# A change to a kernel

A Trainium2 kernel in Tile. Each change is traced through the code before it is run; then its result is given, and at the end why.

## The inputs

From the reference program:

~~~python
D_MODEL = 1024
BATCH = 1
SEQ = 256
DEPTH = 1
MEM_LEN = 256
SSD_HEADS = 16
SSD_HEAD_DIM = 64
SSD_INNER = SSD_HEADS * SSD_HEAD_DIM
SSD_GROUPS = 4
SSD_STATE = 128
SSD_CONV = 4
SSD_CHUNK = 128
SSD_XBC = SSD_INNER + 2 * SSD_GROUPS * SSD_STATE
ATT_HEADS = 16
ATT_HEAD_DIM = 64
ATT_WIDTH = ATT_HEADS * ATT_HEAD_DIM
KV_RANK = 256
IDX_HEADS = 16
IDX_DIM = 64
TOPK_MAX = 256
Q_BLOCK = 128
MEM_HEADS = 4
MEM_HEAD_DIM = D_MODEL // MEM_HEADS
D_FF = 2816
ALPHA = (2.0 * DEPTH) ** 0.25
BETA = (8.0 * DEPTH) ** -0.25
LN_EPS = 1e-5
RMS_EPS = 1e-6
IN_SPLITS = (D_MODEL, D_MODEL, SSD_INNER, SSD_XBC, SSD_HEADS,
             ATT_WIDTH, KV_RANK, IDX_HEADS * IDX_DIM, IDX_DIM, IDX_HEADS)
D_IN = 2 * D_MODEL + SSD_INNER + SSD_XBC + SSD_HEADS + ATT_WIDTH + KV_RANK + IDX_HEADS * IDX_DIM + IDX_DIM + IDX_HEADS
_first_inputs = first_inputs
_narrow_inputs = first_inputs
DEPTH_2 = 2
CHUNK = 64
N_A_LAYERS = DEPTH_2 // 2
N_B_LAYERS = DEPTH_2 - N_A_LAYERS
TOP_K = 2
def setup_inputs(seed=0):
    out = dict(first_inputs(seed))
    for name, value in second_inputs(seed + 1).items():
        if name != "x":
            out[name + "_2"] = value
    for name, value in third_inputs(seed + 2).items():
        if name != "x":
            out[name + "_3"] = value
    return out
def setup_inputs(seed=0):
    import zlib
    import numpy as np
    out = dict(_drawn_inputs(seed))
    spreads = {}
    factors = {'q_norm_a_3': 8.0,
     'k_norm_a_3': 8.0,
     'q_norm_b_3': 8.0,
     'k_norm_cmp_3': 8.0,
     'k_norm_sel_3': 8.0,
     'k_norm_win_3': 8.0,
     'cmp_pos_k_3': 8.0,
     'cmp_pos_v_3': 6.624}
    for name, (base, spread) in spreads.items():
        noise = np.random.default_rng([zlib.crc32(name.encode()), seed]).standard_normal(out[name].shape)
        drawn = base * np.exp(spread * noise) if base else spread * noise
        out[name] = jnp.asarray(drawn.astype(out[name].dtype))
    for name, factor in factors.items():
        out[name] = (out[name] * factor).astype(out[name].dtype)
    return out
~~~

## The kernel

This version passes the check below. Parts that the changes do not touch are left out, as marked.

~~~python
import math
from contextlib import ExitStack
from functools import partial
import numpy as np
import concourse.bass as bass
import concourse.tile as tile
from concourse import mybir
F32 = mybir.dt.float32
F32R = mybir.dt.float32r
I32 = mybir.dt.int32
U8 = mybir.dt.uint8
AF = mybir.ActivationFunctionType
OP = mybir.AluOpType
AX = mybir.AxisListType
PSUM = bass.MemoryType.PSUM
S = 256
D = 1024
NEG = -1e30
class K:
    def __init__(self, tc, ctx, inp):
        self.tc, self.nc, self.inp = tc, tc.nc, inp
        pool = lambda name, bufs, **kw: ctx.enter_context(tc.tile_pool(name=name, bufs=bufs, **kw))
        self.raw = pool("raw", 4)
        self.wh = pool("wh", 4)
        self.wl = pool("wl", 4)
        self.big = pool("big", 12)
        self.work = pool("work", 1)
        self.small = pool("small", 3)
        self.const = pool("const", 1)
        self.mm = pool("mm", 3, space=PSUM)
        self.ps = pool("ps", 5, space=PSUM)
# ... lines 32 to 38 stand in the diff
            t = self.const.tile(list(src.shape), F32, name="c_" + name)
            if queue is not None:
                queue.dma_start(t, src)
            else:
                self.load(t, src)
            self.consts[name] = t
        return self.consts[name]
    def u8(self, dtype=F32, name="u8"):
# ... lines 47 to 53 left out
    def w(self, kb, shape=None, dtype=F32, name="w"):
        t = self.work.tile([128, 256 * kb], dtype, name=name, tag=f"w{kb}", bufs={1: 7, 2: 4, 4: 5}[kb])
        if shape is None or len(shape) == 1:
            return t if shape is None else t[:, :shape[0]]
        names = "abcd"[:len(shape)]
        return t[:, :int(np.prod(shape))].rearrange(f"p ({' '.join(names)}) -> p {' '.join(names)}", **dict(zip(names, shape)))
    def bcast(self, src, n, name):
        t = self.w(1 if n <= 256 else 4, [n], F32, name)
        self.load(t, bass.AP(tensor=src.tensor, offset=src.offset, ap=[[0, 128], [1, n]]))
        return t
    def load(self, dst, src):
        if self.mark is None:
            self.nc.sync.dma_start(dst, src)
        else:
            with self.tc.issue_after(self.mark.ins):
                self.nc.sync.dma_start(dst, src)
    def split(self, H, L, src):
        self.nc.scalar.copy(H, src)
        self.nc.vector.tensor_tensor(L, src, H, op=OP.subtract)
# ... lines 73 to 78 stand in the diff
        for c0, m in segs:
            if callable(w):
                self.mark = w(rv[:, :, o:o + m], k0, g, c0, m)
            else:
# ... lines 83 to 97 stand in the diff
            f()
    def evacuate(self, todo):
        self.flush()
        self.pend = [f for f in [f() for f in todo] if callable(f)]
    @staticmethod
    def extent(blk):
        return (blk[0][0], sum(m for _, m in blk)) if isinstance(blk, list) else blk
    def linear(self, xs, w, cols, evac, tiles=2, rows=128):
        nc = self.nc
        kn = len(xs)
        for blk in cols:
            segs = blk if isinstance(blk, list) else [blk]
            n = sum(m for _, m in segs)
            sub = [(c, min(512, n - c)) for c in range(0, n, 512)]
            acc = [[self.mm.tile([128, 512], F32, name="mm") for _ in sub] for _ in range(tiles)]
            step = 8 if n <= 256 else min(4, 2048 // n)
            group = 8 if tiles == 2 else step
            starts = [0] + list(range(kn % group or group, kn, group))
            for k0, k1 in zip(starts, starts[1:] + [kn]):
                g = k1 - k0
                ws = []
                for j in range(0, g, step):
                    ws += self.weights(w, k0 + j, min(step, g - j), blk)
                for t in range(tiles):
                    for j in range(g):
                        h, l = (v[:, t, :rows] for v in xs[k0 + j])
                        first, last = k0 + j == 0, k0 + j == kn - 1
                        wh, wl = ws[j]
                        for i, (c, m) in enumerate(sub):
                            p = acc[t][i][:rows, :m]
                            nc.tensor.matmul(p, h, wh[:, c:c + m], start=first, stop=False)
                            nc.tensor.matmul(p, h, wl[:, c:c + m], start=False, stop=False)
                        for i, (c, m) in enumerate(sub):
                            nc.tensor.matmul(acc[t][i][:rows, :m], l, wh[:, c:c + m], start=False, stop=last)
            col = lambda i: segs[i][0] if len(segs) == len(sub) else segs[0][0] + sub[i][0]
            self.evacuate([partial(evac, t, col(i), sub[i][1], acc[t][i][:rows, :sub[i][1]]) for t in range(tiles) for i in range(len(sub))])
    def linear_t(self, xs, w, cols, evac, pairs=False):
        nc = self.nc
        kn = len(xs)
        for blk in cols:
            c0, n = self.extent(blk)
            m = n // 128
            acc = [self.mm.tile([128, 2, 256], F32, name="mm") for _ in range((m + 1) // 2)]
            for k0 in range(0, kn, 4):
                g = min(4, kn - k0)
                ws = self.weights(w, k0, g, blk)
                for i in range(m):
                    s = slice(i * 128, i * 128 + 128)
                    o = acc[i // 2][:, i % 2].rearrange("p (t n) -> p t n", t=2)
                    for j in range(g):
                        h, l = xs[k0 + j]
                        k = k0 + j
                        wh, wl = ws[j]
                        first = k == 0 and i % 2 == 0
                        nc.tensor.matmul(o, wh[:, s], h, start=first, stop=False, skip_group_check=True)
                        nc.tensor.matmul(o, wh[:, s], l, start=False, stop=False, skip_group_check=True)
                        nc.tensor.matmul(o, wl[:, s], h, start=False, stop=(k == kn - 1), skip_group_check=True)
            if pairs:
                self.evacuate([partial(evac, c0 + i * 256, acc[i]) for i in range(m // 2)])
            else:
                self.evacuate([partial(evac, c0 + i * 128, acc[i // 2][:, i % 2]) for i in range(m)])
# ... lines 159 to 161 left out
    def transpose_split(self, src, t, out, c0, n, pool=None):
        nc = self.nc
        ident = self.const_in("ident")
        for c in range(0, n, 4):
            m = min(4, n - c)
            p = (pool or self.ps).tile([128, 4, 128], F32, name="ps" if pool is None else "mm")
            for j in range(m):
                nc.tensor.transpose(p[:, j], src[:, (c + j) * 128:(c + j + 1) * 128], ident)
            a = c0 + c
            H, L = out
            self.split(H[:, t, a:a + m], L[:, t, a:a + m], p[:, :m])
    def split_tokens(self, x, n=8, pool=None):
        out = [(self.operand("xh"), self.operand("xl")) for _ in range((n + 7) // 8)]
        for t in range(2):
            for i, o in enumerate(out):
                m = min(8, n - 8 * i)
                self.transpose_split(x[:, t, i * 1024:i * 1024 + m * 128], t, o, 0, m, pool)
        return self.pairs(out, n)
# ... lines 180 to 182 left out
    def rstd(self, out, var, eps, scale=1.0):
        nc = self.nc
        r, n = var.shape
        v = self.small.tile([128, n], F32, name=f"var{n}")[:r]
        if scale == 1.0:
            nc.vector.tensor_scalar(v, var, eps, None, op0=OP.add)
        else:
            nc.vector.tensor_scalar(v, var, scale, eps, op0=OP.mult, op1=OP.add)
        nc.gpsimd.tensor_tensor(out, v, self.mhalf[:r].to_broadcast([r, n]) if n > 1 else self.mhalf[:r], op=OP.pow)
    def setup(self):
# ... lines 193 to 197 left out
        one = self.const.tile([128, 1], F32, name="ones")
        self.nc.gpsimd.memset(one, 1.0)
        self.ones = one.to_broadcast([128, 128])
        self.nc.scalar.copy(self.small.tile([128, 1], F32, name="first"), one)
# ... lines 202 to 206 left out
    def normalize(self, r, stats, eps, gb, out):
        nc = self.nc
        g, b = gb
        mv = self.small.tile([128, 2], F32, name="mv")
        nc.vector.bn_aggr(mv, stats)
        rs = self.small.tile([128, 1], F32, name="rs")
        self.rstd(rs, mv[:, 1:2], eps)
        for c in range(0, D, 512):
            o = slice(c, c + 512)
            nc.vector.scalar_tensor_tensor(r[:, o], r[:, o], mv[:, 0:1], g[:, o], op0=OP.subtract, op1=OP.mult)
            nc.vector.scalar_tensor_tensor(out[:, o], r[:, o], rs, b[:, o], op0=OP.mult, op1=OP.add)
# ... lines 218 to 229 left out
    def ffn(self, xs, w_in, w_out, hidden, make):
        nc = self.nc
        n = hidden // 128
        tiles = [(self.operand("hh"), self.operand("hl")) for _ in range((n + 7) // 8)]
        for c0 in range(0, hidden, 512):
            w = min(512, hidden - c0)
            sg = self.w(4, [2, 512], name="sg")
            def gate(t, c, m, p):
# ... lines 238 to 256 left out
    def silu(self, out, x, n, scale=None, half=0.5):
        nc = self.nc
        t = self.work.tile([128, 512], F32, name="tanh", bufs=2)[:, :n]
        nc.scalar.activation(t, x, AF.Tanh, scale=half)
# ... lines 261 to 267 left out
        nc.scalar.activation(out, x, AF.Tanh, scale=half)
# ... lines 269 to 288 left out
def attend64(k, t, q, key, addend, value, finish, more=None):
# ... lines 290 to 325 left out
def dsa(k, xs, sm, w_in, kv_norm_w, w_uk, w_uv):
# ... lines 327 to 347 left out
    for t in range(2):
        c = sm[:, t, 16:272]
        junk = k.w(1, name="junk")
        ss = k.small.tile([128, 1], F32, name="ss")
        nc.vector.scalar_tensor_tensor(junk, c, 1.0, c, op0=OP.mult, op1=OP.mult, accum_out=ss)
        rs = k.small.tile([128, 1], F32, name="rs")
        k.rstd(rs, ss, 1e-6, 1.0 / 256)
        nc.vector.scalar_tensor_tensor(c, c, rs, kvw, op0=OP.mult, op1=OP.mult)
# ... lines 356 to 379 left out
    later = k.const_in("spos")
# ... lines 381 to 445 left out
def ssd(k, sm, xc, sz, dt_bias, a_log, d_skip, norm_w):
    nc = k.nc
    ident, tri = k.const_in("ident"), k.const_in("tri")
    small = lambda name, shape=(2, 16): k.small.tile([128] + list(shape), F32, name=name, bufs=1)
    dtb, al, ds = small("dtb", (16,)), small("al", (16,)), small("ds", (16,))
    for t, src in ((dtb, dt_bias), (al, a_log), (ds, d_skip)):
        k.load(t, bass.AP(tensor=src.tensor, offset=src.offset, ap=[[0, 128], [1, 16]]))
    raw = small("raw")
# ... lines 454 to 532 left out
    nw = k.bcast(norm_w, D, "nw")
    for t in range(2):
        ss = k.small.tile([128, 4], F32, name="ss4")
        rs = k.small.tile([128, 4], F32, name="rs4")
        for g in range(4):
            o = slice(g * 256, g * 256 + 256)
            nc.vector.tensor_tensor(y[:, t, o], y[:, t, o], sz[:, t, o], op=OP.mult)
            junk = k.w(1, name="junk")
# ... lines 541 to 589 left out
        p = k.mm.tile([128, 2, 256], F32, name="mm")
# ... lines 591 to 609 left out
def hybrid_layer(k, x, a):
# ... lines 611 to 613 left out
    norm = lambda n: k.layer_norm_params(w(n + "_g"), w(n + "_b"))
# ... lines 615 to 618 left out
    xs = k.split_tokens(x1)
    w_in = w("w_in")
# ... lines 621 to 644 left out
    mv = k.tok("mv")
# ... lines 646 to 652 left out
    x3 = k.tok("x3")
    memory_xattn(k, k.split_tokens(x2), mkt, mv, w("w_mq"), w("w_mo"), k.residual_norm(x2, alpha, 1e-5, norm("ln3"), x3),
                 lambda: values(1536, 2048))
    x4 = k.tok("x4")
# ... lines 657 to 659 left out
def retention(k, xs, w_in, w_out, evac):
# ... lines 661 to 677 left out
    k.linear_t(xs, w_in, blocks(0, 1024), rotate(q), pairs=True)
    k.linear_t(xs, w_in, blocks(1024, 2048), rotate(kk), pairs=True)
# ... lines 680 to 689 left out
    def gated(t, c, n, g):
# ... lines 691 to 699 left out
        mv = k.small.tile([128, 2], F32, name="mv")
        rs = k.small.tile([128, 1], F32, name="rs")
        nc.vector.bn_stats(s, p)
        nc.vector.bn_aggr(mv, s)
        k.rstd(rs, mv[:, 1:2], 1e-5)
        y = k.w(2, [512], F32, "ry")
        nc.vector.tensor_scalar(y, p, mv[:, 0:1], rs, op0=OP.subtract, op1=OP.mult)
        nc.vector.tensor_tensor(y, y, sg, op=OP.mult)
        return lambda: k.transpose_split(y, t, ys[h // 2], h % 2 * 4, 4)
    k.linear(xs, w_in, blocks(4096, 6144), gated)
    k.flush()
    k.linear(k.pairs(ys, 16), w_out, blocks(0, 1024), evac)
def stick_breaking(k, xs, w_kv, w_q, w_out, evac):
    nc = k.nc
    rtri, sneg = (k.load_rows(k.inp["c_" + n], 1, n) for n in ("nrtri", "sneg"))
    spos = k.const_in("spos")
    kt, qt, v = k.act8(F32, "sk"), k.act8(F32, "sq"), k.tok("sv")
    values = lambda c0, c1: k.linear(xs, w_kv, blocks(c0, c1), lambda t, c, n, p: nc.scalar.copy(v[:, t, c - 1024:c - 1024 + n], p))
# ... lines 718 to 720 left out
    def evac_q(c, p):
        last[:] = [nc.scalar.activation(qt[:, c // 128], p, AF.Copy, scale=0.125)]
# ... lines 723 to 726 left out
    s0, s1 = slice(0, 128), slice(128, 256)
    es = [k.u8(F32, "sbe")[:, :4 * 384].rearrange("p (h n) -> p h n", n=384) for _ in range(4)]
    for h in range(16):
        o = slice(64 * (h % 2), 64 * (h % 2) + 64)
# ... lines 731 to 738 left out
        nc.scalar.activation(a, a, AF.Exp, scale=-1.0)
# ... lines 740 to 742 left out
        nc.vector.tensor_tensor(d, d, spos[:, None, :].to_broadcast([128, 2, 128]), op=OP.mult)
# ... lines 744 to 746 left out
        nc.vector.tensor_tensor(e[:, 128:384].rearrange("p (m n) -> p m n", m=2), p[:, 128:384].rearrange("p (m n) -> p m n", m=2),
                                sneg[:, None, :].to_broadcast([128, 2, 128]), op=OP.add)
# ... lines 749 to 751 left out
    for h0 in range(0, 16, 4):
        po = k.ps.tile([128, 2, 256], F32, name="ps")
        for h in range(h0, h0 + 4):
            o = slice(64 * (h % 2), 64 * (h % 2) + 64)
            e = es[h // 4][:, h % 4]
            po_h = po[o, (h - h0) // 2]
            hv = slice(h * 64, h * 64 + 64)
# ... lines 759 to 761 left out
        c = slice(h0 // 2, h0 // 2 + 2)
        k.split(ys[0][0][:, :, c], ys[0][1][:, :, c], po.rearrange("p c (t n) -> p t c n", t=2))
    k.linear(k.pairs(ys, 8), w_out, blocks(0, 1024), evac)
CAP = 96
CAPS = [96] * 5 + [64] * 3
PAIRS = [(0, 5), (1, 6), (2, 7), (3, 4)]
LEAD = 4
def expert(k, pool, xg, o, cap, w_in, w_out, hidden, evac, first=None, midway=None):
# ... lines 770 to 773 left out
    hs = [k.u8(F32, "eh")[:, :16 * cap].rearrange("p (c t) -> p c t", c=16) for _ in range(2)]
# ... lines 775 to 778 left out
    def accumulators():
        name = "mm" if pool is k.mm else "ps"
        return [pool.tile([128, 512], F32, name=name) for _ in range(groups)]
# ... lines 782 to 784 left out
        for c in range(m):
            nc.tensor.transpose(p[:, c], h[0:64, c * 128:c * 128 + 128], ident[0:64, 0:64])
        dst = hidden_units(c0 // 128, 2 * m)[:, :, g * 32:g * 32 + 32].rearrange("p (s c) t -> p c s t", s=2)
        nc.vector.tensor_copy(dst, p.rearrange("p c (s t) -> p c s t", s=2))
    pend = []
    def flush():
        for f in pend:
            f()
# ... lines 793 to 799 stand in the diff
    for c0 in starts:
        w = min(1024, hidden - c0)
        sub = w // 2
        acc = accumulators()
        per = 1024 // w
        for c in range(0, 8, per):
            raw = piece().rearrange("p (k g n) -> p k g n", k=per, g=2)
            for i in range(per):
                src = w_in[(c + i) * 128:(c + i) * 128 + 128].rearrange("p (g n) -> p g n", g=2)[:, :, c0:c0 + w]
                k.mark = nc.sync.dma_start(raw[:, i], src)
            for g in range(groups):
                for i in range(per):
                    for j in range(4):
                        nc.tensor.matmul(acc[g][32 * j:32 * j + 32, :sub], xg[:, c + i, o + 32 * g:o + 32 * g + 32],
                                         raw[:, i, j // 2, j % 2 * sub:j % 2 * sub + sub], start=(c + i == 0), stop=(c + i == 7),
                                         tile_position=(0, 32 * j), skip_group_check=True)
            if c + per == 2:
                flush()
            if c + per == 8:
                for g in range(groups):
                    h = k.wl.tile([128, 1024], F32, name="wl")[:, :512]
                    nc.scalar.activation(h[64:128, :sub], acc[g][0:64, :sub], AF.Silu)
                    nc.vector.tensor_tensor(h[0:64, :sub], h[64:128, :sub], acc[g][64:128, :sub], op=OP.mult)
                    pend.append(partial(turn, g, h, c0, sub))
# ... lines 824 to 827 left out
    for i in range(0, n, 2):
        raw = piece().rearrange("p (g n) -> p g n", g=2)
        k.mark = nc.sync.dma_start(raw, w_out[i * 128:i * 128 + 256].rearrange("(g p) n -> p g n", p=128))
        for g in range(groups):
            for j in range(4):
                c = i + j // 2
                nc.tensor.matmul(acc[g][32 * j:32 * j + 32], hidden_units(c)[:, 0, 32 * g:32 * g + 32],
                                 raw[:, j // 2, j % 2 * 512:j % 2 * 512 + 512], start=(i == 0), stop=(i == n - 2),
# ... lines 836 to 843 left out
def moe(k, x, xs, w_router, w_in, w_out, y, before_rest):
# ... lines 845 to 847 left out
    iota = k.load_rows(k.inp["c_iota"], 1, "iota")
    low = k.load_rows(k.inp["c_low"], 1, "low")
    hidden = w_out.shape[1]
    small = lambda name, shape=(2, 8), dtype=F32: k.small.tile([128] + list(shape), dtype, name=name, bufs=1)
    wr = k.w(1, [8, 8], F32, "wr")
    k.load(wr, w_router.rearrange("(c p) e -> p c e", p=128))
    wrh, wrl = k.w(1, [8, 8], F32R, "wrh"), k.w(1, [8, 8], F32R, "wrl")
    k.split(wrh, wrl, wr)
# ... lines 856 to 869 left out
    sel, gate = small("sel"), small("gate")
    a, b = k.w(1, [2, 8, 8], F32, "cmp"), k.w(1, [2, 8, 8], F32, "cmp")
    others = lg[:, :, None, :].to_broadcast([128, 2, 8, 8])
    own = lg[:, :, :, None].to_broadcast([128, 2, 8, 8])
    nc.vector.tensor_tensor(a, others, own, op=OP.is_gt)
    nc.vector.tensor_tensor(b, others, own, op=OP.is_equal)
    nc.vector.tensor_tensor(b, b, low.rearrange("p (a b) -> p a b", a=8)[:, None].to_broadcast([128, 2, 8, 8]), op=OP.mult)
# ... lines 877 to 881 left out
    nc.vector.tensor_tensor(gate, lg, mx[:, :, None].to_broadcast([128, 2, 8]), op=OP.subtract)
    nc.scalar.activation(gate, gate, AF.Exp)
    nc.vector.tensor_tensor(gate, gate, sel, op=OP.mult)
    nc.vector.tensor_reduce(ss, gate, axis=AX.X, op=OP.add)
    nc.vector.reciprocal(ss, ss)
    nc.vector.tensor_tensor(gate, gate, ss[:, :, None].to_broadcast([128, 2, 8]), op=OP.mult)
# ... lines 888 to 891 left out
    slot = small("slot")
    nc.vector.scalar_tensor_tensor(slot, sel, -1e4, p[:, 0:16].rearrange("p (t e) -> p t e", t=2), op0=OP.mult, op1=OP.add)
    nc.vector.tensor_scalar(slot, slot, 9999.0, None, op0=OP.add)
# ... lines 895 to 898 left out
    rows = lambda v: v[:, :, None].to_broadcast([128, 8, 8])
    cols = lambda v: v[:, None, :].to_broadcast([128, 8, 8])
# ... lines 901 to 905 left out
    nc.vector.tensor_tensor(a[:, 0], cols(length), rows(length), op=OP.is_gt)
    nc.vector.tensor_tensor(b[:, 0], cols(length), rows(length), op=OP.is_equal)
# ... lines 908 to 910 left out
    at = k.w(1, [8, 8], F32, "at")
    nc.vector.tensor_tensor(at, cols(rank), rows(eight), op=OP.is_equal)
    def ordered(name, v):
        a, out = square(), small(name)
        for t in range(2):
            nc.vector.tensor_tensor(a[:, t], at, cols(v[:, t]), op=OP.mult)
        nc.vector.tensor_reduce(out, a, axis=AX.X, op=OP.add)
        return out
    slots, gates = ordered("slots", slot), ordered("gates", gate)
    a = square()
    nc.vector.tensor_tensor(a[:, 0], at, cols(eight), op=OP.mult)
    number = small("number", (8,), I32)
    with nc.allow_low_precision("small whole numbers"):
        nc.vector.tensor_reduce(number, a[:, 0], axis=AX.X, op=OP.add)
    caps, beyond, over = small("caps", (8,)), small("beyond", (8,)), small("over", (1,))
    for i, cap in enumerate(CAPS):
        if i == 0:
            nc.vector.tensor_scalar(caps, at[:, 0], float(cap), None, op0=OP.mult)
        else:
# ... lines 930 to 938 stand in the diff
    for t in range(2):
        k.split(xt[0][:, t], xt[1][:, t], x[:, t])
    def pick(P, o, cap, col, off):
        for t in range(2):
            nc.vector.tensor_scalar(P[:, t, o:o + cap], iota[:, off:off + cap], col(t), None, op0=OP.is_equal)
    def gather(P, n):
        xg = k.u8(F32, "xg")[:, :8 * n].rearrange("p (c n) -> p c n", c=8)
        for c in range(0, 8, 2):
            p = k.ps.tile([128, 2, 256], F32, name="ps")
            for j in range(2):
                for i in range(2):
                    for t in range(2):
                        nc.tensor.matmul(p[:, j, :n], xt[i][:, t, (c + j) * 128:(c + j) * 128 + 128], P[:, t, :n],
                                         start=(i + j + t == 0), stop=(i + t == 2), skip_group_check=True)
            nc.scalar.copy(xg[:, c:c + 2], p[:, :, :n])
        return xg
    def back(P, o, cap):
        pt = k.w(1, [2, 128], F32R, "pback")
        p = k.ps.tile([128, 2, 128], F32, name="ps")
        for t in range(2):
            nc.tensor.transpose(p[:cap, t], P[:, t, o:o + cap].bitcast(F32), ident)
        nc.any.tensor_copy(pt[:cap], p[:cap])
        return pt
    def dense(P, w):
        def first(h):
            sg = k.w(4, [2, 512], F32, "sg")
            parts = [k.w(4, [2, 512], F32R, n) for n in ("dh", "dl")]
            def gate(t, c, m, p):
                nc.scalar.activation(sg[:, t], p, AF.Silu)
            def up(t, c, m, p):
                nc.vector.tensor_tensor(sg[:, t], sg[:, t], p, op=OP.mult)
                k.split(parts[0][:, t], parts[1][:, t], sg[:, t])
            k.linear(xs, w, [(0, 512)], gate)
            k.linear(xs, w, [(hidden, 512)], up)
            p = k.ps.tile([128, 4, CAP], F32, name="ps")
            for c in range(4):
                for i in range(2):
                    for t in range(2):
                        nc.tensor.matmul(p[:, c], parts[i][:, t, c * 128:c * 128 + 128], P[:, t, 0:CAP],
                                         start=(c + i + t == 0), stop=(i + t == 2), skip_group_check=True)
            nc.scalar.copy(h[:, 0:4], p)
        return first
    stats = small("mstats", (2, 2, 6))
    def run(pool, xg, o, cap, wi, wo, pt, g, last, first=None, midway=None):
        made = []
        def evac(i, p):
            if not made:
                made.append(k.w(4, [2, 512], F32, "res"))
            res = made[0]
            odd = k.wh.tile([128, 1024], F32, name="wh")[:, :512]
            nc.scalar.copy(odd[:64], p[64:128])
            for c in range(2):
                nc.vector.tensor_tensor(res[32 * i:32 * i + 32, c], odd[32 * c:32 * c + 32], p[32 * c:32 * c + 32], op=OP.add)
        yield from expert(k, pool, xg, o, cap, wi, wo, hidden, evac, first, midway)
        f = [v.tile([128, 1024], F32R, name=m).rearrange("p (c n) -> p c n", c=2) for v, m in ((k.wh, "wh"), (k.wl, "wl"))]
        k.split(f[0][:cap], f[1][:cap], made[0][:cap])
        for c in range(2):
            for t in range(2):
                q = k.ps.tile([128, 512], F32, name="ps")
                for i in range(2):
                    nc.tensor.matmul(q, pt[:cap, t], f[i][:cap, c], start=(i == 0), stop=(i == 1))
                o = slice(c * 512, c * 512 + 512)
                nc.vector.scalar_tensor_tensor(y[:, t, o], q, g(t), y[:, t, o], op0=OP.mult, op1=OP.add)
                if last:
                    nc.vector.bn_stats(stats[:, t, c], y[:, t, o])
    def pair(two):
        P = k.w(2, [2, sum(CAPS[r] for r in two)], F32R, "P")
        o = 0
        pts = []
        for r in two:
            pick(P, o, CAPS[r], lambda t: slots[:, t, r:r + 1], 0)
            pts.append(back(P, o, CAPS[r]))
            o += CAPS[r]
        return P, gather(P, o), pts
    def numbered(r):
        with tc.issue_after(k.mark.ins):
            e = nc.values_load(number[0:1, r:r + 1], engines=[mybir.EngineType.SP], min_val=0, max_val=7)
# ... lines 1016 to 1023 stand in the diff
        for i, r in enumerate(two):
# ... lines 1025 to 1052 stand in the diff
    nc = k.nc
    w = lambda n: a[n + "_2"]
    alpha = 4.0 ** 0.25
    norm = lambda n, i: k.layer_norm_params(w(n + "_g")[i], w(n + "_b")[i])
    x1 = k.tok("x1")
    retention(k, k.split_tokens(x), w("ret_w_in")[0], w("ret_w_out")[0], k.residual_norm(x, alpha, 1e-5, norm("ln_mix", 0), x1))
    x2 = k.tok("x2")
    k.ffn(k.split_tokens(x1), w("ffn_w_in")[0], w("ffn_w_out")[0], 2816,
          lambda: k.residual_norm(x1, alpha, 1e-5, norm("ln_ffn", 0), x2))
    x3 = k.tok("x3")
    stick_breaking(k, k.split_tokens(x2), w("sb_w_kv"), w("sb_w_q")[0], w("sb_w_out")[0],
                   k.residual_norm(x2, alpha, 1e-5, norm("ln_mix", 1), x3))
    y = k.tok("moe_y")
# ... lines 1066 to 1079 stand in the diff
    tab = k.small.tile([33, 16], F32, name="rel", bufs=1)
    nc.gpsimd.memset(tab, 1.0)
    k.load(tab[:32], rel_bias)
    hot = k.w(2, [384], F32, "hot")
    k.load(hot[:33], k.inp["c_buckets"])
    p = k.ps.tile([128, 512], F32, name="ps")
    nc.tensor.matmul(p[:16, :384], tab, hot[:33], start=True, stop=True)
    row = k.w(2, [384], F32, "brow")
    nc.vector.tensor_copy(row[:16], p[:16, :384])
    dram = nc.dram_tensor("bias_rows", [128, 16, 384], F32, kind="Internal").ap()
    nc.scalar.dma_start(dram.rearrange("p h n -> h p n"), row[:16, None, :].to_broadcast([16, 128, 384]))
    return dram
def windows(k, kv2, pc):
# ... lines 1093 to 1097 left out
    parts = k.w(4, [2, 16, 32], F32R, "wins")
    k.split(parts[:, 0], parts[:, 1], win.rearrange("p m g c -> p m (g c)"))
    return [(parts[:, 0, m:m + 1], parts[:, 1, m:m + 1]) for m in range(16)]
def compress(k, xs, w1, w2):
    nc = k.nc
    hid = k.w(1, name="hid")
    k.linear(xs, w1, [(0, 256)], lambda t, c, n, p: nc.scalar.activation(hid[:32], p, AF.Gelu_apprx_tanh), tiles=1, rows=32)
# ... lines 1105 to 1112 left out
def third_params(k, a):
    nc = k.nc
    w = lambda n: a[n + "_3"][0]
    gr = k.w(1, [2, 64], F32, "gr")
    for i, n in enumerate(("q_norm_a", "k_norm_a", "q_norm_b", "k_norm_sel", "k_norm_win")):
        k.load(gr[i:i + 1], bass.AP(tensor=w(n).tensor, offset=w(n).offset, ap=[[0, 1], [0, 2], [1, 64]]))
    p = k.ps.tile([128, 512], F32, name="ps")
    nc.tensor.transpose(p[:, :5], gr[:5].rearrange("p a b -> p (a b)"), k.const_in("ident")[:5, :5])
    gains = k.small.tile([128, 5], F32, name="gains", bufs=1)
    nc.vector.tensor_copy(gains, p[:, :5])
    for i in (0, 2):
        nc.vector.tensor_scalar(gains[:, i:i + 1], gains[:, i:i + 1], 0.125, None, op0=OP.mult)
    pos = []
    for n in ("cmp_pos_k", "cmp_pos_v"):
        pr = k.w(1, [128], F32, "pr")
        k.load(pr[:16], w(n).rearrange("(m l) d -> m (l d)", l=2))
        p = k.ps.tile([128, 512], F32, name="ps")
        nc.tensor.transpose(p[:, :16], pr[:16], k.const_in("ident")[:16, :16])
# ... lines 1131 to 1144 stand in the diff
    return each, (k.pairs([parts], 8),) + tuple([v[:, t:t + 1] for t in range(2)] for v in (rs, half))
def third_block(k, x, a, rows, params, entry, out):
    nc = k.nc
    w = lambda n: a[n + "_3"][0]
    ident = k.const_in("ident")
    w_in = w("w_in")
    gains, pos = params
    xs, rms, hrms = entry
    def inv_norm(t, p, n):
        sq = k.w(2, [n, 64], F32, "sq")
        nc.scalar.activation(sq, p.rearrange("p (h d) -> p h d", d=64), AF.Square, scale=rms[t])
        ss, rs = k.small.tile([128, n], F32, name=f"hss{n}"), k.small.tile([128, n], F32, name=f"hrs{n}")
        nc.vector.tensor_reduce(ss, sq, axis=AX.X, op=OP.add)
        k.rstd(rs, ss, 1e-6, 1.0 / 64)
        return rs
    def to_features(n, dst, t, gain):
        p = k.ps.tile([128, 4, 128], F32, name="ps")
        m = n.shape[-1] // 128
        for j in range(m):
            nc.tensor.transpose(p[:, j], n[:, j * 128:j * 128 + 128], ident)
        nc.scalar.activation(dst[:, :, t * 128:t * 128 + 128], p[:, :m], AF.Copy, scale=gain)
    def normed(dst, gain):
        def evac(t, c, m, p):
            n = k.w(2, [512], F32, "hn")
            nc.scalar.activation(n, p, AF.Copy, scale=rms[t])
            rs = inv_norm(t, p, 8)
            def rest():
                v = n.rearrange("p (h d) -> p h d", d=64)
                nc.vector.tensor_tensor(v, v, rs[:, :, None].to_broadcast([128, 8, 64]), op=OP.mult)
# ... lines 1174 to 1179 left out
    gb = k.small.tile([128, 2, 24], F32, name="gb", bufs=1)
    def twice(t, p, o, dst, gain=None):
        rs = inv_norm(t, p[:, o:o + 128], 2) if gain is not None else None
        n = k.w(1, [2, 2, 64], F32, "tw")
        nc.vector.tensor_scalar(n, p[:, o:o + 128].rearrange("p (g d) -> p g d", g=2)[:, :, None, :].to_broadcast([128, 2, 2, 64]),
                                rms[t], None, op0=OP.mult)
        def features():
            for g in range(2):
                nc.vector.tensor_scalar(n[:, g], n[:, g], rs[:, g:g + 1], None, op0=OP.mult)
# ... lines 1189 to 1198 left out
        return both if gain is None else features
    def mixed(t, c, n, p):
        if c == 2560:
            todo = [twice(t, p, i * 128, kv2[:, i]) for i in range(2)] + [twice(t, p, 256, qkb[:, 4:6], gains[:, 3:4])]
            nc.scalar.activation(vt[:, t, 512:640], p[:, 384:512], AF.Copy, scale=rms[t])
            return lambda: [f() for f in todo]
        else:
            todo = twice(t, p, 0, qkb[:, 6:8], gains[:, 4:5])
# ... lines 1207 to 1213 stand in the diff
    bias = [k.act8(F32, f"bias{j}") for j in range(2)]
    for j in range(2):
        k.load(bias[j], bass.AP(tensor=rows.tensor, offset=rows.offset + 127 + 8 * 384 * j, ap=[[16 * 384 - 1, 128], [384, 8], [1, 256]]))
    ht, w2 = compress(k, wins[0], w("cmp_w1_k"), w("cmp_w2_k"))
    p = k.ps.tile([128, 512], F32, name="ps")
    for c in range(2):
        nc.tensor.matmul(p[:32, :64], ht[:, c], w2[:, c], start=(c == 0), stop=(c == 1))
    gc = k.w(1, [64], F32, "gc")
    k.load(gc, bass.AP(tensor=w("k_norm_cmp").tensor, offset=w("k_norm_cmp").offset, ap=[[0, 128], [1, 64]]))
    kn = k.w(1, [2, 64], F32, "kn")
    ss, rs = k.small.tile([128, 1], F32, name="ss"), k.small.tile([128, 1], F32, name="rs")
    nc.vector.tensor_copy(kn[:32, 0], p[:32, :64])
    nc.vector.scalar_tensor_tensor(kn[:32, 1], kn[:32, 0], 1.0, kn[:32, 0], op0=OP.mult, op1=OP.mult, accum_out=ss[:32])
    k.rstd(rs[:32], ss[:32], 1e-6, 1.0 / 64)
    for j in (1, 0):
        nc.vector.scalar_tensor_tensor(kn[:32, j], kn[:32, 0], rs[:32], gc[:32], op0=OP.mult, op1=OP.mult)
    p = k.ps.tile([128, 512], F32, name="ps")
    nc.tensor.transpose(p[:, :32], kn[:32].rearrange("p a b -> p (a b)"), ident[:32, :32])
    kct = k.small.tile([128, 2, 16], F32, name="kct", bufs=1)
    nc.vector.tensor_copy(kct.rearrange("p a b -> p (a b)"), p[:, :32])
    k.linear(xs, w_in, [(0, 512)], normed(qka[:, 0:4], gains[:, 0:1]))
    k.linear(xs, w_in, [(512, 512)], normed(qka[:, 4:8], gains[:, 1:2]))
    zs = k.tok("zs")
    k.linear(xs, w_in, [(1536, 512)], lambda t, c, n, p: k.silu(zs[:, t, 0:512], p, 512, rms[t], hrms[t]))
# ... lines 1238 to 1248 left out
    k.sigmoid(gb, gb)
    y = k.tok("y")
    k.claim(nc, y)
    valid = k.load_rows(k.inp["c_cvalid"], 1, "cvalid")
    for t in range(2):
        ts = slice(t * 128, t * 128 + 128)
        yb = y[:, t, 512:1024].rearrange("p (h d) -> p h d", h=8)
        gate = gb[:, t].rearrange("p (h c) -> p h c", c=3)
        pp = [k.ps.tile([128, 4, 16], F32, name="ps") for _ in range(2)]
        for h_ in range(8):
            o = slice(64 * (h_ % 2), 64 * (h_ % 2) + 64)
# ... lines 1260 to 1262 left out
        ok = valid[:, t * 32:t * 32 + 15][:, None, :].to_broadcast([128, 8, 15])
        no = valid[:, t * 32 + 16:t * 32 + 31][:, None, :].to_broadcast([128, 4, 15])
# ... lines 1265 to 1269 left out
        nc.vector.tensor_tensor(sc, sc, mx[:, :, None].to_broadcast([128, 8, 15]), op=OP.subtract)
# ... lines 1271 to 1274 left out
        nc.vector.tensor_tensor(sums, sums, gate[:, :, 0], op=OP.mult)
# ... lines 1276 to 1284 left out
        nc.vector.tensor_tensor(yb, p.rearrange("p g (h d) -> p (g h) d", d=64), sums[:, :, None].to_broadcast([128, 8, 64]), op=OP.mult)
    for t in range(2):
# ... lines 1287 to 1289 left out
        gate = gb[:, t].rearrange("p (h c) -> p h c", c=3)
        add = lambda j: lambda h: bias[j][:, h, 256 - ns:]
        def finish_a(po, ri):
            nc.vector.tensor_tensor(ya, po, ri[:, :, None].to_broadcast([128, 8, 64]), op=OP.mult)
        def finish_b(c):
            def finish(po, ri):
                nc.vector.tensor_tensor(ri, ri, gate[:, :, c], op=OP.mult)
                u = k.w(2, [8, 64], F32, "ob")
                nc.vector.tensor_tensor(u, po, ri[:, :, None].to_broadcast([128, 8, 64]), op=OP.mult)
                nc.vector.tensor_tensor(yb, yb, u, op=OP.add)
            return finish
        half = lambda h_: slice(64 * (h_ % 2), 64 * (h_ % 2) + 64)
# ... lines 1302 to 1305 left out
    k.linear(xs, w_in, [(3352, 512)], lambda t, c, n, p: k.silu(zs[:, t, 512:1024], p, 512, rms[t], hrms[t]))
    gm = [k.tok("gm") for _ in range(2)]
    k.linear(xs, w_in, blocks(3864, 5912), lambda t, c, n, p: k.sigmoid(gm[(c - 3864) // 1024][:, t, (c - 3864) % 1024:(c - 3864) % 1024 + n], p, hrms[t]))
# ... lines 1309 to 1359 left out
def build(tc, a, out):
    with ExitStack() as ctx:
# ... lines 1362 to 1368 left out
        x, params, entry = second_block(k, x, a)
# ... lines 1370 to 1382 left out
~~~

## The check

Each version is built for the chip and then run in the instruction-level simulator with its race detector on. The run must end, and the outputs must be finite and agree with the reference within bounds. A version can fail by a data race, a semaphore race, a deadlock, NaN or inf, wrong values, a read of memory that it has not written, or a refusal by the build. The simulator fills memory that was never written with NaN and refuses most reads of bytes that still belong to an earlier tile. Tile gives a tile its slot at its first write; tiles of one tag take their slots in the order in which the code first writes them, while other ready work may be reordered; a deadlock over slots is found when the kernel is built. The race detector takes semaphore waits and drains, with what follows from them, as order. Queue order serves between TensorE's matmuls and transposes, except in the row-tile case below; on another engine it does not order a compute instruction's write after an earlier compute instruction's read, whatever the distance. It also counts as data races, when nothing orders them, two engines on one PSUM bank and 32-partition quadrant, reads included; two matmuls from different row tiles of one tiling mode into one bank and quadrant; and two Pool instructions in which different Q7 cores both read or both write the same 16 partitions, the cores being counted from each operand's start partition. A wait on an engine's compute instruction covers its earlier compute instructions. Most reads of SBUF or PSUM bytes last written under another tensor's name are refused, padding included.

## Change 1, to the kernel above

~~~diff
--- before.py
+++ after.py
@@ -32,7 +32,8 @@
         self.consts = {}
         self.mark = None
         self.pend = []
-        self.pieces = 0
+        self.pieces, self.rooms = 0, 4
+        self.ready = {}
     def const_in(self, name, queue=None):
         if name not in self.consts:
             src = self.inp["c_" + name]
@@ -73,6 +74,27 @@
     def weights(self, w, k0, g, cols):
         segs = cols if isinstance(cols, list) else [cols]
         n = sum(m for _, m in segs)
+        raw, halves = self.ready.pop((k0, str(cols)), None) or (self.fetch(w, k0, g, cols), [])
+        out = []
+        per = 4 if n <= 256 else 2 if n <= 512 else 1
+        for j in range(0, g, per):
+            m = min(per, g - j)
+            H, L = halves.pop(0) if halves else self.halves(raw[:, j * n:(j + m) * n])
+            out += [(H[:, i * n:(i + 1) * n], L[:, i * n:(i + 1) * n]) for i in range(m)]
+        return out
+    def halves(self, raw):
+        n = raw.shape[-1]
+        H = self.wh.tile([128, 1024], F32R, name="wh")
+        L = self.wl.tile([128, 1024], F32R, name="wl")
+        self.split(H[:, :n], L[:, :n], raw)
+        return H, L
+    def ahead(self, w, cols):
+        for k0 in range(0, 8, 4):
+            raw = self.fetch(w, k0, 4, cols)
+            self.ready[k0, str(cols)] = raw, [] if k0 else [self.halves(raw[:, :1024])]
+    def fetch(self, w, k0, g, cols):
+        segs = cols if isinstance(cols, list) else [cols]
+        n = sum(m for _, m in segs)
         raw = self.raw.tile([128, 2048], F32, name="wr")
         rv = raw[:, :g * n].rearrange("p (g n) -> p g n", g=g)
         o = 0
@@ -83,15 +105,7 @@
                 src = w[k0 * 128:(k0 + g) * 128, c0:c0 + m].rearrange("(g p) n -> p g n", p=128)
                 self.mark = self.nc.sync.dma_start(rv[:, :, o:o + m], src)
             o += m
-        out = []
-        per = 4 if n <= 256 else 2 if n <= 512 else 1
-        for j in range(0, g, per):
-            m = min(per, g - j)
-            H = self.wh.tile([128, 1024], F32R, name="wh")
-            L = self.wl.tile([128, 1024], F32R, name="wl")
-            self.split(H[:, :m * n], L[:, :m * n], raw[:, j * n:(j + m) * n])
-            out += [(H[:, i * n:(i + 1) * n], L[:, i * n:(i + 1) * n]) for i in range(m)]
-        return out
+        return raw
     def flush(self):
         todo, self.pend = self.pend, []
         for f in todo:
@@ -793,7 +807,7 @@
         pend.clear()
     def piece():
         k.pieces += 1
-        if k.pieces % 7 < 4:
+        if k.pieces % 7 < k.rooms:
             return k.raw.tile([128, 2048], F32, name="wr")
         return k.u8(F32, "wr")
     starts = list(range(512 if first else 0, hidden, 1024))
@@ -930,9 +944,8 @@
             nc.vector.scalar_tensor_tensor(caps, at[:, i], float(cap), caps, op0=OP.mult, op1=OP.add)
     nc.vector.tensor_tensor(beyond, cnt, caps, op=OP.subtract)
     nc.vector.tensor_reduce(over, beyond, axis=AX.X, op=OP.max)
-    more = small("more", (2,), I32)
-    for i in range(2):
-        nc.vector.tensor_scalar(more[:, i:i + 1], over, CAP * i + 0.5, 8.0, op0=OP.is_gt, op1=OP.mult)
+    more = small("more", (1,), I32)
+    nc.vector.tensor_scalar(more, over, 0.5, 8.0, op0=OP.is_gt, op1=OP.mult)
     late = small("late")
     nc.vector.tensor_tensor(late, slot, caps[:, None, :].to_broadcast([128, 2, 8]), op=OP.subtract)
     xt = [k.u8(F32R, n).rearrange("p (t d) -> p t d", t=2) for n in ("xth", "xtl")]
@@ -1016,8 +1029,12 @@
         return [w[bass.ds(e, 1)].rearrange("e d h -> (e d) h") for w in (w_in, w_out)]
     made = [pair(PAIRS[0])]
     weights = [(w_in[0], w_out[0])]
+    loops = []
     def prepare(n):
-        made.append(pair(PAIRS[n]))
+        if n < 4:
+            made.append(pair(PAIRS[n]))
+        else:
+            loops.append(nc.values_load(more[0:1, 0:1], min_val=0, max_val=8))
     for n, two in enumerate(PAIRS):
         P, xg, pts = made[n]
         going = []
@@ -1025,28 +1042,29 @@
             wi, wo = (w_in[0], w_out[0]) if r == 0 else numbered(r)
             going.append(run((k.mm, k.ps)[i], xg, CAPS[two[0]] * i, CAPS[r], wi, wo, pts[i],
                              partial(lambda r, t: gates[:, t, r:r + 1], r), r == PAIRS[-1][1],
-                             dense(P, wi) if r == 0 else None, partial(prepare, n + 1) if i and n < 3 else None))
+                             dense(P, wi) if r == 0 else None, partial(prepare, n + 1) if i else None))
             for _ in range(0 if i else LEAD):
                 next(going[0])
         done = object()
         while going:
             going = [g for g in reversed(going) if next(g, done) is not done][::-1]
     before_rest()
-    for r in range(2):
-        k.mark = None
-        n = nc.values_load(more[0:1, r:r + 1], min_val=0, max_val=8)
-        with tc.For_i(0, n, 1) as e:
-            one = k.small.tile([128, 8], F32, name="one")
-            nc.sync.dma_start(one, k.inp["c_ident"][bass.ds(e, 1), 0:8].to_broadcast([128, 8]))
-            col, junk = k.small.tile([128, 2, 2], F32, name="ecol"), k.small.tile([128, 8], F32, name="ejunk")
-            for t in range(2):
-                for i, m in enumerate((late, gate)):
-                    nc.vector.scalar_tensor_tensor(junk, m[:, t], 1.0, one, op0=OP.mult, op1=OP.mult, accum_out=col[:, t, i:i + 1])
+    k.mark = None
+    k.rooms = 0
+    with tc.For_i(0, loops[0], 1) as e:
+        one = k.small.tile([128, 8], F32, name="one")
+        nc.sync.dma_start(one, k.inp["c_ident"][bass.ds(e, 1), 0:8].to_broadcast([128, 8]))
+        col, junk = k.small.tile([128, 2, 2], F32, name="ecol"), k.small.tile([128, 8], F32, name="ejunk")
+        for t in range(2):
+            for i, m in enumerate((late, gate)):
+                nc.vector.scalar_tensor_tensor(junk, m[:, t], 1.0, one, op0=OP.mult, op1=OP.mult, accum_out=col[:, t, i:i + 1])
+        wi, wo = (w[bass.ds(e, 1)].rearrange("e d h -> (e d) h") for w in (w_in, w_out))
+        for r in range(2):
             P = k.w(2, [2, 2 * CAP], F32R, "P")
             pick(P, 0, CAP, lambda t: col[:, t, 0:1], CAP * r)
-            for _ in run(k.mm, gather(P, CAP), 0, CAP, w_in[bass.ds(e, 1)].rearrange("e d h -> (e d) h"), w_out[bass.ds(e, 1)].rearrange("e d h -> (e d) h"),
-                back(P, 0, CAP), lambda t: col[:, t, 1:2], True):
+            for _ in run(k.mm, gather(P, CAP), 0, CAP, wi, wo, back(P, 0, CAP), lambda t: col[:, t, 1:2], True):
                 pass
+    k.rooms = 4
     k.mark = None
     return stats
 def second_block(k, x, a):
@@ -1066,14 +1084,24 @@
     for t in range(2):
         nc.scalar.mul(y[:, t], x3[:, t], alpha)
     later = []
-    stats = moe(k, x3, k.split_tokens(x3), w("moe_w_router")[0], w("moe_w_in")[0], w("moe_w_out")[0], y,
-        lambda: later.extend((norm("ln_ffn", 1), third_params(k, a))))
-    gb, (nw, *params) = later
+    def before_rest():
+        g, b = norm("ln_ffn", 1)
+        nw, *params = third_params(k, a)
+        gw, bw = nw, k.w(4, name="bw")
+        nc.gpsimd.tensor_tensor(bw, b, nw, op=OP.mult)
+        nc.gpsimd.tensor_tensor(gw, g, nw, op=OP.mult)
+        k.ahead(a["w_in_3"][0], THIRD_FIRST)
+        later.extend(((g, b), (gw, bw), params))
+    stats = moe(k, x3, k.split_tokens(x3), w("moe_w_router")[0], w("moe_w_in")[0], w("moe_w_out")[0], y, before_rest)
+    gb, gw, params = later
     x4 = k.tok("x4")
-    each, entry = third_entry(k, x4, nw)
+    each, entry = third_entry(k, x4)
     for t in range(2):
-        k.normalize(y[:, t], stats[:, t], 1e-5, gb, x4[:, t])
-        each(t)
+        mv = k.small.tile([128, 2], F32, name="mv")
+        nc.vector.bn_aggr(mv, stats[:, t])
+        rs = k.small.tile([128, 1], F32, name="rs")
+        k.rstd(rs, mv[:, 1:2], 1e-5)
+        each(t, y[:, t], mv[:, 0:1], rs, gw, gb)
     return x4, params, entry
 def bias_rows(k, rel_bias):
     nc = k.nc
@@ -1131,14 +1159,20 @@
         pos.append(k.small.tile([128, 16], F32, name=n, bufs=1))
         nc.vector.tensor_copy(pos[-1], p[:, :16])
     return k.bcast(w("norm_w"), D, "nw"), gains, pos
-def third_entry(k, x, nw):
+THIRD_FIRST = (2560, 512)
+def third_entry(k, x):
     nc = k.nc
     h = k.tok("h")
     parts = (k.operand("xh"), k.operand("xl"))
     ss, rs, half = (k.small.tile([128, 2], F32, name=n, bufs=1) for n in ("xss", "xrs", "xhalf"))
-    def each(t):
-        nc.vector.tensor_tensor(h[:, t], x[:, t], nw, op=OP.mult)
-        k.transpose_split(h[:, t], t, parts, 0, 8)
+    def each(t, y, mean, scale, gw, gb):
+        for (g, b), out in ((gw, h[:, t]), (gb, x[:, t])):
+            for c in range(0, D, 512):
+                o = slice(c, c + 512)
+                nc.vector.scalar_tensor_tensor(out[:, o], y[:, o], mean, g[:, o], op0=OP.subtract, op1=OP.mult)
+                nc.vector.scalar_tensor_tensor(out[:, o], out[:, o], scale, b[:, o], op0=OP.mult, op1=OP.add)
+            if g is gw[0]:
+                k.transpose_split(h[:, t], t, parts, 0, 8)
         nc.scalar.activation(h[:, t], x[:, t], AF.Square, accum_out=ss[:, t:t + 1])
         k.rstd(rs[:, t:t + 1], ss[:, t:t + 1], 1e-6, 1.0 / D)
         nc.gpsimd.tensor_scalar(half[:, t:t + 1], rs[:, t:t + 1], 0.5, None, op0=OP.mult)
@@ -1207,7 +1241,7 @@
             nc.scalar.activation(vt[:, t, 640:768], p[:, 128:256], AF.Copy, scale=rms[t])
             nc.vector.tensor_scalar(gb[:, t], p[:, 256:280], rms[t], None, op0=OP.mult)
             return todo
-    k.linear(xs, w_in, [(2560, 512), (3072, 280)], mixed)
+    k.linear(xs, w_in, [THIRD_FIRST, (3072, 280)], mixed)
     k.linear(xs, w_in, [(2048, 512)], normed(qkb[:, 0:4], gains[:, 2:3]))
     wins = [windows(k, kv2[:, i], pos[i]) for i in range(2)]
     k.linear(xs, w_in, [(1024, 512)], lambda t, c, n, p: nc.scalar.activation(vt[:, t, 0:512], p, AF.Copy, scale=rms[t]))
~~~

### Trace

1. The hunks in order.
- `K.__init__`: adds `rooms = 4` and the dict `ready`.
- `weights`: split into `fetch` (tag `wr`, 4 slots), `halves` (tags `wh`, `wl`, 4 slots each) and `ahead`, which stores two raw tiles and one H/L pair in `ready`.
- End of the old `weights`: now `return raw`.
- `piece`: the threshold becomes `k.rooms`.
- `more`: shape (2,) becomes (1,).
- `prepare`: n = 4 loads the loop count.
- Overflow loops: two `For_i` become one, with `r` inside and `k.rooms = 0`.
- `second_block`: `before_rest` adds `bw` (tag `w4`, 5 slots), two GpSimd products and `k.ahead`. The normalisation moves into `each`.
- `third_entry`: writes `h` and `x` from `y`.
- `third_block`: uses `THIRD_FIRST`.

2. `weights` without a stored entry. `self.ready.pop(..., None) or (...)` yields `(fetch, [])`. For n = 512, g = 4, per = 2: j = 0 splits `raw[:, 0:1024]`, j = 2 splits `raw[:, 1024:2048]`. `halves` takes n = 1024 from the slice, equal to the old `m * n`. The slices are unchanged.

3. Does the stored entry match its consumer? `ahead` stores keys `(0, "(2560, 512)")` and `(4, "(2560, 512)")`. In `fetch`, `segs = [(2560, 512)]`, n = 512, g = 4, filling 2048 columns. The consumer `k.linear(xs, w_in, [THIRD_FIRST, ...])` has kn = 8, step = `min(4, 2048 // 512)` = 4, group = 8, `starts` = [0]. It calls `weights(w, 0, 4, blk)` and `weights(w, 4, 4, blk)`. The first pops the stored pair for j = 0, covering `raw[:, :1024]`, and splits j = 2 anew. The second splits both. The source `a["w_in_3"][0]` equals `w("w_in")` of `third_block`. Between `ahead` and that call, the loop's `run` has `first=None`, so no `k.linear` in the printed body can pop the key. Both entries reach the right call.

4. Loop count. `CAP * 0 + 0.5` = 0.5, so `more` equals the old `more[:, 0]`. The r = 1 pass now runs whenever `over > 0.5`. When `over` ≤ 96, `pick` compares `iota[:, 96:192]` with `late` values that are below 96 for the expert's own tokens and above 9900 for all others, so P is zero and `y` gains zero. `bn_stats` is rewritten on each pass, the last after the final update of `y`. `prepare(4)` is handed to the i = 1 run of n = 3, rank 4. The line calling `midway` is left out; the same hook carries `prepare(1..3)`, whose results `made[n]` needs. `more` is written long before that point.

5. Tag `wr` across the loop. `ahead` writes two raw tiles, both read after the loop, leaving 2 of 4 slots. With `k.rooms = 0`, `k.pieces % 7 < 0` is never true, so every piece in the body comes from `k.u8`. The raw tag is not requested in the body. After the loop the third `wr` tile, for (3072, 280), finds a free slot.

6. Pool `big`, 12 slots. Live in the body: `y`, `xt[0]`, `xt[1]`, `xg`, two `hs`: six, plus streaming pieces. The definitions of `u8`, `tok` and `operand` are left out. Six remaining slots are enough for pieces that are each consumed before the next few are written.

7. Tag `wh` across the loop: does the held H starve the body? One slot is held until `third_block`, leaving 3. In `run`, `evac` takes `odd` per group, 3 groups for cap 96, each released after its two `tensor_tensor` adds. `f[0]` is written after all adds, since `k.split(..., made[0][:cap])` reads `res`. No tile waits on a later one.

8. Tag `wl`: one slot held, 3 left. At `c + per == 8` the code writes `h` for g = 0, 1, 2 and defers `turn`. The value of `groups` is left out; accumulators of 32 tokens and `mm` with 3 slots give 3. The turns run at `c + per == 2` of the next block: with w = 1024, per = 1, that is c = 1, before the next three `h` at c = 7. A last block with w = 512 has per = 2 and flushes at c = 0. A last block with w = 256 would have per = 4 and skip the flush; `hidden` is not printed. That width is taken not to occur. The peak is three live `h` plus the held L: exactly 4. The flush after the last block is left out; the `w_out` matmuls that read the last block's `hidden_units` need its turns, so the turns precede those matmuls and `f[1]`.

9. Tag `w4`, 5 slots. Held over the loop: `nw` (`bcast` with n = 1024 gives `w(4)`), new `bw`, and `g`, `b`, whose allocation in `layer_norm_params` is left out; through `bcast` they would take two more. That makes 4 held. The body needs `res` once per `run`; `res` of r = 0 is released by the split into `f`, before `res` of r = 1 is written. One free slot suffices. Before the loop, `res` of the last pair releases without depending on `bw`, so `bw` gets its slot. After the loop all four are released by `each(1)`.

10. Tags `w2` and `w1`. `P` is made twice per trip, `pt` twice; `w2` has 4 slots, `w1` has 7. The first `P` dies after `gather` and `back`.

11. GpSimd products. Operands `bw`, `b`, `nw`, `g` are [128, 1024] fp32 SBUF tiles from partition 0, so no PSUM is touched. `bw = b * nw` reads `nw`, then `gw` aliases `nw` and overwrites it. That is a write after read on one engine. The Trainium skill, "GPSIMD Engine Reference", warns that consecutive Pool instructions are no barrier between cores; both are tracked accesses to the tile `nw` outside any critical section, so Tile places the semaphore. The order is right too: `bw` uses the unscaled `nw`. `bw` is fully written before its first read in `each`.

12. `each`. First pass: `h = (y - mean) * gw * rs + bw` = `nw * ((y - mean) * g * rs + b)`, the old `x * nw`. `y` is no longer overwritten, so the second pass reads the original for `x`. `g is gw[0]` holds only on the first pass, since `gw[0]` is the `nw` object. The Square then overwrites `h[:, t]` after the transposes read it, a cross-engine dependency on one tile. `mv` and `rs` use tags with 3 slots, two trips. All inputs start at partition 0.

13. Slots after the loop. The first block uses `wh`/`wl` four times: the held pair plus three new, exactly 4, as g = 8 at per = 2 needs. `transpose_split` writes `parts`, not these tags.

14. `ahead` sets `k.mark` to a DMA outside the loop; `k.mark = None` follows before `For_i`, so no `issue_after` edge crosses into the body from it.

15. Weighing. No fault is certain. The riskiest new access is the pair H/L and `bw` held across `For_i`, which leaves `wl` at 4 of 4 and `w4` at 5 of 5. The line `if c + per == 2: flush()` frees the three `h` in time, and `k.rooms = 0` keeps the body off `wr`. A slot deadlock at build time is the remaining possibility, resting on lines left out. The version is expected to pass.

Verdict before the run: it passes the check (chance of passing: 66 in 100).

### Result

The version deadlocked.

~~~text
DeadlockException: Deadlock detected!
Tile wl_17760 (needed by I-17574, BassTileLoopBlock from kernel.py::1054) is waiting for a slot of tag 'wl' (without tag= or offset=, a tile's tag is its name) of pool 'wl' (bufs=4); only 1 of that tag's slots is held (by wl_17569), but this control-flow block can't start until as many are free as its body uses.
Tile wr_19582 (needed by I-19583, InstDMACopy from kernel.py::106) is waiting for a slot of tag 'wr' (without tag= or offset=, a tile's tag is its name) of pool 'raw' (bufs=4); all of that tag's slots are held by wr_17566, wr_17572, wr_19456, wr_19466.
If the tiles on a line above must be live at the same time, raise bufs= for their tag or give some of them another tag.
  line 1413, in kernel: with tile.TileContext(nc) as tc:
~~~

## Trying a fix

The loop block at 1054 waits for `wl_17760`; the message says one `wl` slot is held, by `wl_17569`, and the block needs as many free as its body uses. `ahead` calls `self.halves(raw[:, :1024])` before the loop; that pair is last read in `third_block`, behind the loop. So three of four slots are free, never more, and the body wants four. `wh` holds its H likewise. `wr_19582` follows: `wr_17566` and `wr_17572` are stored, `wr_19456` and `wr_19466` belong to work behind the loop. A repair must keep tags that the body uses free across it, so the split moves behind the loop. The same slip likely stands in `w4`: `nw`, `bw` and likely `g`, `b` leave one slot for two `res`. Tag `wr`, unused in the body, can hold `bw`.

~~~diff
--- before.py
+++ after.py
@@ -92,5 +92,5 @@
         for k0 in range(0, 8, 4):
             raw = self.fetch(w, k0, 4, cols)
-            self.ready[k0, str(cols)] = raw, [] if k0 else [self.halves(raw[:, :1024])]
+            self.ready[k0, str(cols)] = raw, []
     def fetch(self, w, k0, g, cols):
         segs = cols if isinstance(cols, list) else [cols]
@@ -1088,5 +1088,5 @@
         g, b = norm("ln_ffn", 1)
         nw, *params = third_params(k, a)
-        gw, bw = nw, k.w(4, name="bw")
+        gw, bw = nw, k.raw.tile([128, 2048], F32, name="wr")[:, :1024]
         nc.gpsimd.tensor_tensor(bw, b, nw, op=OP.mult)
         nc.gpsimd.tensor_tensor(gw, g, nw, op=OP.mult)
~~~

No `wh` or `wl` tile now lives across the loop, and `w4` holds likely three of five slots beside two `res`. Tag `wr` holds `bw` and two fetched tiles, three of four, while `k.rooms = 0` keeps the body off it. Behind the loop the stored tiles are freed by their splits and `bw` by `each(1)`, so later fetches proceed. The remaining risk is pool `big`, which now takes every piece of the body, and faults hidden by the build stop. Chance of passing: 76 in 100.

The patched version passed the check.

The run confirms that the block starts once no `halves` pair is held over the loop; the patched version was not run on a chip. The patch cures the fault and keeps both early fetches, but gives up the early first split. Moving `bw` to `wr` was not tested alone: the first message names no `w4` wait, and counting `g` and `b` there rests on left-out lines, so that need is unproven. The try's sentence that a repair must keep the tags that the body uses free is too strict: `nw` still holds a slot of `w4` over the loop, the body takes `res` from the same tag, and the patched version passes. Enough free slots are what the block needs.

## Why change 1 failed

The deciding rule comes from the message: a control-flow block cannot start until as many slots of a tag are free as its body uses beyond those that tiles used by the body already hold. Slots released inside the body do not help it to start, and the held L cannot be released before the loop: its readers are matmuls in `third_block` whose other operand is made from `y`, which the body updates. Standing behind the loop in the code is not by itself the reason, since the message shows `wr_19456` and `wr_19466`, tiles of work behind the loop, already holding slots while the block waits. In the passing kernel the body wrote to `wl` too, but its weight halves in `wh` and `wl` were made only in `weights`, for the matmuls that followed at once, so none lived across the loop.

On a chip. The build stops while the instructions are being ordered, so no program exists and nothing reaches a chip.

The trace in hindsight. Step 8 reached the spot and closed it wrongly: "The peak is three live `h` plus the held L: exactly 4." It assumed that inside `For_i` slots are handed out tile by tile, so that peak liveness decides, where the message's rule applies at loop entry. Its count of three also rests on left-out lines; the message shows only that the body uses more slots of `wl` than the three that were free. The change's own `k.rooms = 0`, which keeps the body off the held tag `wr`, pointed at the same hazard for `wl`.

Steps 6, 7, 9 and 10 used the same liveness test. The pass bears out the outcome for `big`, `w2` and `w1`, though not that way of counting. Steps 7 and 9 stay unsettled: the message names no wait on `wh` or `w4`, and the patched version holds neither H nor `bw` in those tags over the loop. Step 15 repeats the error when it leans on `flush()` freeing the three `h` in time: a release inside the body does not help a block that cannot start.

To carry over. When a change holds a tile that the body does not use across a control-flow block, such as a `tc.For_i`, whose body allocates the same tag, compare `bufs` minus such held tiles with the slots the body uses; the block does not start while fewer than that are left, and a release inside the body comes too late to help.
